# A change to a kernel

A Trainium2 kernel in raw Bass. Each change is traced through the code before it is run; then its result is given, and at the end why.

## The inputs

From the reference program:

~~~python
D_MODEL = 1024
BATCH = 1
SEQ = 256
DEPTH = 2
HEAD_DIM = 64
ROPE_THETA = 10000.0
A_Q_HEADS = 8
A_KV_HEADS = 2
A_WINDOW = 128
A_BLOCK = 128
B_Q_HEADS = 8
B_Q_RANK = 256
B_IDX_HEADS = 8
B_IDX_DIM = HEAD_DIM
B_TOPK_MAX = 256
B_QBLOCK = 128
C_HEADS = 16
C_BLOCK = 256
C_TOPK = 3
C_QCHUNK = 16
D_FF = 4 * D_MODEL
N_EVEN = (DEPTH + 1) // 2
N_ODD = DEPTH // 2
DN_ALPHA = (2 * DEPTH) ** 0.25
DN_BETA = (8 * DEPTH) ** -0.25
LN_EPS = 1e-5
RMS_EPS = 1e-6
AB_WIDTHS = (A_Q_HEADS * HEAD_DIM, A_KV_HEADS * HEAD_DIM, A_KV_HEADS * HEAD_DIM,
             B_Q_RANK, HEAD_DIM, HEAD_DIM, B_IDX_DIM, B_IDX_HEADS)
AB_IN_WIDTH = sum(AB_WIDTHS)
AB_MIX_WIDTH = (A_Q_HEADS + B_Q_HEADS) * HEAD_DIM
C_WIDTH = C_HEADS * HEAD_DIM
GRID_W = 64
NUM_MIXERS = 2
MIX_WIDTH = D_MODEL
A_HEADS = MIX_WIDTH // HEAD_DIM
A_WIN_ROWS = 8
A_WIN_COLS = 16
B_Q_HEADS_2 = MIX_WIDTH // HEAD_DIM
B_KV_HEADS = 4
B_QBLK = 128
ROPE_SECTION = HEAD_DIM // 2
PLE_DIM = 256
NORM_EPS = 1e-6
def setup_inputs(seed=0):
    out = dict(first_inputs(seed))
    for name, value in second_inputs(seed + 1).items():
        if name != "x":
            out[name + "_2"] = value
    return out
def setup_inputs(seed=0):
    import zlib
    import numpy as np
    out = dict(_drawn_inputs(seed))
    spreads = {}
    factors = {'ab_q_norm': 8.0,
     'ab_sinks': 8.0,
     'norm_g_2': 3.835,
     'a_rpb_2': 6.535,
     'b_q_norm_2': 8.0,
     'b_k_norm_2': 8.0,
     'ple_norm_g_2': 4.694}
    for name, (base, spread) in spreads.items():
        noise = np.random.default_rng([zlib.crc32(name.encode()), seed]).standard_normal(out[name].shape)
        drawn = base * np.exp(spread * noise) if base else spread * noise
        out[name] = __import__('jax').numpy.asarray(drawn.astype(out[name].dtype))
    for name, factor in factors.items():
        out[name] = (out[name] * factor).astype(out[name].dtype)
    return out
~~~

## The kernel

This version passes the check below. Parts that the changes do not touch are left out, as marked.

~~~python
from contextlib import ExitStack
import numpy as np
import concourse.bass as bass
from concourse import mybir
F32 = mybir.dt.float32
F32R = mybir.dt.float32r
BF16 = mybir.dt.bfloat16
I32 = mybir.dt.int32
U32 = mybir.dt.uint32
ALU = mybir.AluOpType
ACT = mybir.ActivationFunctionType
AX = mybir.AxisListType.X
P = 128
S = 256
T = S // P
D = 1024
KD = D // P
HD = 64
FF = 4 * D
N_SUB = 4
ALPHA = 4 ** 0.25
LN_EPS = 1e-5
RMS_EPS = 1e-6
SCALE = HD ** -0.5
MASKED = -1e30
PICKED = -3e38
GRID = 64
IW_SCALE = 8 ** -0.5 * HD ** -0.5
TWO_PI = 2 * np.pi
C1 = 6.28125
C2 = float(np.float32(np.round((TWO_PI - C1) * 2 ** 20) / 2 ** 20))
C3 = float(np.float32(TWO_PI - C1 - C2))
ROUND = 1.5 * 2 ** 23
RSQRT_MAGIC = float(0x5F3759DF)
TILE = 2048
ADA_ORDER = ((0, 0), (0, 1), (0, 2), (1, 0), (1, 1), (1, 2), (2, 0), (2, 1), (3, 0), (3, 1), (2, 2), (3, 2))
LATE = {(3, 0), (3, 1)}
BY_MATMUL = {(0, 0), (0, 1), (0, 2), (1, 0), (1, 1), (1, 2), (2, 2), (3, 2)}
RAW_SLOTS = 5
PAIRS_HELD = 3
BANDED = 4
HIGH_SLOTS = 3
UPDATED_BY_VECTOR = (1, 3)
TURNED_OUT = ("window", "sparse", "causal")
NORMED_BY_SCALAR = ("window",)
CONST = {}
_at = 0
for _name, _n in (("ident", P), ("ones", 1), ("sel", 2), ("four", 1), ("axcos", T * HD), ("axsin", T * HD), ("near", GRID),
                  ("causal", P), ("window", P), ("invf", HD), ("sign", HD)):
    CONST[_name] = (_at, _at + _n)
    _at += _n
N_CONST = _at
N_KEPT = CONST["causal"][0]
VEC_A = {"ada_b": 0, "c": 96}
N_VEC_A = 104
VEC_B = {"ln_g": 0, "ln_b": 32, "norm_g": 64, "ple_g": 80, "q_norm": 96}
N_VEC_B = 98
def constants():
    out = np.zeros((P, N_CONST), np.float32)
    def put(name, value):
        a, b = CONST[name]
        out[:, a:b] = value
    row = np.arange(P)[:, None]
    col = np.arange(P)[None, :]
    put("ident", np.eye(P))
    put("ones", 1.0)
    put("sel", np.stack([np.isin(np.arange(P), (32 * c, 64 + 32 * c)) for c in range(2)], 1))
    put("four", np.isin(np.arange(P), (0, 32, 64, 96))[:, None])
    put("causal", np.where(col <= row, 0.0, -MASKED))
    put("window", np.where(col > row, 0.0, -MASKED))
    inv = 10000.0 ** (-np.arange(0, HD, 2) / HD)
    put("invf", np.concatenate([inv, inv])[None, :])
# ... lines 73 to 84 left out
def make_plan(R):
    plan, tiles = [], []
    count = {"split": 0, "ada": 0, "sums": 0, "product": 0, "job": 0, "rows": 0, "cut": 0, "pair": 0, "index": 0, "gated": 0, "ssq": 0, "high": 0, "x": 0, "half": 0}
    cuts = {}
    uses = [0] * 8
# ... lines 90 to 94 left out
    def tick(name, n=1):
        count[name] += n
        return count[name]
    def rows():
        return tick("rows")
    def add(kind, **k):
        plan.append({"kind": kind, **k})
        return plan[-1]
    def banks(pairs=None):
        if pairs is None:
            b = 2 * (pair[0] % 2)
            pair[0] += 1
            pairs = (b, b + 1)
        got = [(b, uses[b]) for b in pairs]
        for b in pairs:
            uses[b] += 1
        return got
    def tile(view, kc, cols, kind, spare=False, look=2):
        tiles.append({"view": view, "kc": kc, "cols": cols, "kind": kind, "n": tick(kind) - 1, "spare": spare, "look": look,
                      "turned": 2 * sum(i["kind"] == "probs" for i in plan)})
        return tiles[-1]["n"]
    def again(n):
        t = next(t for t in tiles if t["kind"] == "split" and t["n"] == n)
        tiles.remove(t)
        tiles.append(t)
    def job(kind, pairs=None, **k):
        return add(kind, banks=banks(pairs), job=tick("job"), **k)
    def linear(w, c0, width, kc, lhs, end, between=None):
        return linears([(w, c0, width, kc, lhs, end)], between)[0]
    def opened(w, c0, width, kc, lhs, end, pairs=None):
        held, own = [], {}
        step = min(4, kc)
        v = w.rearrange("(k p) n -> p k n", p=P)
        def emit(h, ahead=None, ts=(0, 1), cut=None, spare=False, look=2, ends=True):
            if not held:
                held.extend(banks(pairs))
            if h not in own:
                own[h] = tile(v[:, h * step:(h + 1) * step, c0:c0 + width], step, width, "split", spare, look)
            elif ts == (1,):
                again(own[h])
            last = h == kc // step - 1
            it = add("tokens", tile=own[h], kc=step, width=width, lhs=lhs, off=h * step, banks=held, first=h == 0, last=last,
                     cut=cut or cuts[lhs][h], enter=h == 0, ahead_by=ahead, ts=ts)
            if 0 in ts:
                it["half"] = tick("half")
            if last and ends:
                it["end"] = end
                it["ends"] = ts if ends is True else ends
            return it
        return emit
    def evicted(*items):
        return [(b, used + 1) for it in items for b, used in it["banks"]]
    def linears(ofs, between=None):
# ... lines 148 to 168 left out
    def split_rows(src, chunks, dst, wait, affine=None, halves=(0, 1), turned=None, after=None, pairs=None):
        for half in halves:
            a = 4 * half
            n = min(4, chunks - a)
            nb = (n + 1) // 2
            if turned:
                it = turned[half]
                plan.append(it)
                it["kind"] = "turn_split"
            else:
                it = job("turn_split", pairs if chunks <= 4 else (4 + 2 * half, 5 + 2 * half), src=src, a=a, n=n, dst=dst,
                         wait=wait, affine=affine)
            if src == "x" and updated:
                it["updated"] = updated[half]
            it["banks"] = it["banks"][:nb]
            if nb == 1:
                uses[it["banks"][0][0] + 1] -= 1
            it["after"] = after or []
            it["high"] = tick("high")
            place = it["banks"][0][0] % 4
            it["emptied"] = cut_of.get(place, 0)
            tick("cut", nb)
            cut_of[place] = cut_of[(place + 1) % 4] = count["cut"]
            cuts[dst] = (count["cut"] if a == 0 else cuts[dst][0], count["cut"])
    def split_out(half, last):
        if half == 0:
            projected[0] = max(i["tile"] for i in plan if i["kind"] == "tokens" and i["lhs"] == "ht")
        add("split_out", a=4 * half, after=evicted(last), projected=projected[0], high=tick("high"))
        tick("cut", 2)
        cuts["ht"] = (count["cut"] if half == 0 else cuts["ht"][0], count["cut"])
    projected = [0]
    def gate_row(s, pairs=None):
        how, value = ada_end[s, 2]
        it = job("gate_row", pairs, s=s, how=how, after=value)
        summed[2] = it["job"]
        return it
    def turn(cols, slots, after, wait=0, shared=0, bank=7, engine="act"):
        return add("turn", cols=cols, slots=slots, after=after, wait=wait, shared=shared, engine=engine, banks=banks((bank,)), job=tick("job"))
    def turn_all(cols, slot, after, wait, places):
        got = []
        for i, b in enumerate(places):
            got.append(turn(cols[2 * i:2 * i + 2], (slot + 2 * i, slot + 2 * i + 1), after, wait, bank=b))
        return got
    def prepare(n):
        add("prepare", until=count["split"] - 1 + n)
    def attention(spec):
        g0 = count["pair"]
        tick("pair", len(spec) // 2)
        held = {}
        def scores(p, turned, pairs=(2, 3), late=False):
            mode, two = spec[2 * p][0], [i[1:] for i in spec[2 * p:2 * p + 2]]
            if p and mode in TURNED_OUT and not late:
                scale(p - 1)
            held[p] = add("scores", mode=mode, heads=two, g=g0 + p, p=p, banks=banks(pairs), after=evicted(*turned))
            if late:
                scale(p - 1)
        def scale(p):
            if "scaled" not in held[p]:
                add("scale", mode=held[p]["mode"], g=g0 + p, scores=held[p]["banks"])
                held[p]["scaled"] = True
        def probs(p):
            if held[p]["mode"] in TURNED_OUT:
                scale(p)
            add("probs", mode=held[p]["mode"], g=g0 + p, p=p, scores=held[p]["banks"], banks=banks((4, 5)))
        def values(p, after=()):
            return add("values", mode=held[p]["mode"], heads=held[p]["heads"], g=g0 + p, p=p, banks=banks((6,)), after=evicted(*after),
                       turned=evicted(next(i for i in plan if i["kind"] == "probs" and i["g"] == g0 + p)))
        return scores, probs, values
    def gated(half, col):
        return add("gated", half=half, col=col + half * 512, n=tick("gated", T))
    ada_end, ada_bank = {}, {}
    def ada_tiles(n, bank=None):
        first = count["ada"]
        tick("ada", n)
        for i in range(first, first + n):
            (s, part), k = ADA_ORDER[i // 4], i % 4
            w = R["ada_w"][s // 2, s % 2].rearrange("(k p) n -> p k n", p=P)
            view = w[:, 2 * k:2 * k + 2, part * D:(part + 1) * D]
            if (s, part) in BY_MATMUL:
                tile(view, 2, D, "product")
                if k == 0:
                    ada_bank[s, part] = banks((bank,))[0]
                it = add("ada_product", n=tiles[-1]["n"], s=s, part=part, k=2 * k, banks=[ada_bank[s, part]])
                if k == 3:
                    end = add("ada_rows", s=s, part=part, banks=[ada_bank[s, part]], products=it["n"] + 1, after=summed.get(part))
                    ada_end[s, part] = ("rows", evicted(end))
            else:
                tile(view, 2, D, "sums")
                it = add("ada_sum", n=tiles[-1]["n"], s=s, part=part, k=2 * k, after=summed.get(part) if k == 0 and (s, part) not in LATE else None)
                if k == 3:
                    ada_end[s, part] = ("sums", 2 * (it["n"] + 1))
    def columns(s, part, pairs=None):
        how, value = ada_end[s, part]
        bk = banks(pairs)
        for b, _ in bk[1:]:
            uses[b] -= 1
        it = add("columns", s=s, part=part, how=how, after=value, banks=bk[:1], job=tick("job"))
        summed[part] = it["job"]
        if part == 1:
            add("affine", s=s)
    def mlp(layer, end):
# ... lines 270 to 274 left out
        def ended(it, bk):
            it["end"] = "hidden"
            it["high"] = tick("high")
            it["emptied"] = max(cut_of.get(b, 0) for b, _ in bk)
            tick("cut", 2)
            for b, _ in bk:
                cut_of[b] = count["cut"]
        def entered(s):
            bk = banks((0, 1))
            two = [tile(w1[:, :, h * 256:(h + 1) * 256], KD, 256, "split") for h in range(2)]
            def part(t, h):
                if t:
                    again(two[h])
                it = add("up_tokens", tile=two[h], h=h, t=t, banks=bk, cut=cuts["ht", t], ahead_by=2 * t if h else 1)
                if t == 0:
                    it["half"] = tick("half")
                if h:
                    it["end"] = "biased"
# ... lines 293 to 368 left out
    def norm_ln(s, t):
        rows_of[s, t] = add("ln", s=s, t=t, rows=rows())
    def across(s, t, places, engines):
        for half in range(2):
# ... lines 373 to 384 left out
    def last_tiles(s):
        y[0](1, 2, ts=(0,))
        y[1](1, 1, ts=(0,), spare=True)
        norm_ln(s, 0)
        y[0](1, 2, ts=(1,))
        y[1](1, 1, ts=(1,))
# ... lines 391 to 406 left out
    def norm_rms(i):
        add("rms", ssq=count["ssq"], i=i)
    def x_rows(gain, half):
        split_rows("x", KD, "ht", 0, ("vec", gain), halves=(half,))
    tick("ada", 8)
    def early_product(part, half, k, bank):
        w = R["ada_w"][0, 0].rearrange("(k p) n -> p k n", p=P)
        a = part * D + 512 * half
        tile(w[:, k:k + 4, a:a + 512], 4, 512, "product")
        if k == 0:
            early_bank[part, half] = banks((bank,))
        early_rows[part, half] = add("early_product", n=tiles[-1]["n"], part=part, half=half, k=k, banks=early_bank[part, half])
    def early_columns(part, half, bank):
        add("early_columns", part=part, half=half, first=half == part == 0, after=evicted(early_rows[part, half]), banks=banks((bank,)),
            job=tick("job"))
# ... lines 422 to 470 left out
    scores, probs, values = attention([("window", h // 2, h % 2, 4 + h // 4, 640 + HD * (h // 4), h) for h in range(8)]
                                      + [("sparse", 8 + h // 2, h % 2, 6, 1088, 8 + h) for h in range(8)])
    def index(p, pairs):
        add("index", heads=[(12 + p, half, 7, 2 * p + half) for half in range(2)], p=p, banks=banks(pairs),
            after=evicted(*key_turned, *biq_turned))
# ... lines 476 to 506 left out
    o_last = values(3)
# ... lines 508 to 511 left out
    scores(5, [], right, late=True)
# ... lines 513 to 529 left out
    o_last = values(7)
# ... lines 531 to 538 left out
    scores, probs, values = attention([("causal", h // 2, h % 2, 8 + h // 2, 2048 + HD * h, h) for h in range(16)])
    turned = {}
    def roped(it, c0):
        add("rope", what=[(c0, 8, None, HD)], rows=rows(), after=evicted(it))
        return count["rows"]
    def turn_pair(p, items, wait):
        turned[p] = turn([P * p, D + P * p], (p, 8 + p), evicted(*items), wait)
    pair[0] = 0
    q0 = halves(q[0], 2, True, (0, 1))
# ... lines 548 to 572 left out
    v1 = v[1](1)
    o_last = values(3)
    turn_pair(4, (q1, k1), qk_rows)
    turn_pair(5, (q1, k1), qk_rows)
    scores(4, [turned[4]])
    split_out(0, o_last)
    turn_pair(6, (q1, k1), qk_rows)
    scores(5, [turned[5]]), probs(4)
    turn_pair(7, (q1, k1), qk_rows)
    y = [opened(R["c_w_out"][0], n * 512, 512, KD, "ht", ("y_ln", n, 2), (2 * n, 2 * n + 1)) for n in range(2)]
    y[0](0, 1, ts=(0,))
    scores(6, [turned[6]]), values(4, (v1,)), probs(5)
    scores(7, [turned[7]]), values(5), probs(6)
    y[0](0, 1, ts=(1,))
    values(6), probs(7)
    y[1](0, 1, ts=(0,), look=4)
    o_last = values(7)
    split_out(1, o_last)
    y[1](0, 2, ts=(1,))
    last_tiles(2)
    mlp(1, None)
    def out_rows(i, steps, col):
        w = R[("a" if i == 0 else "b") + "_w_out_2"][0]
        y = [opened(w, n * 512, 512, KD, "ht", ("y_rms", n), (2 * n, 2 * n + 1)) for n in range(2)]
        def split(half):
            rows_of_half = first_gated if i == 0 and half == 0 else gated(half, col)
            split_rows("o", KD, "ht", 0, halves=(half,), after=("gated", rows_of_half["n"]))
        steps(y, split)
        for n in range(2):
            it = y[n](1, 2)
            updated[n] = ("bank", evicted(it))
            if n == 0:
                if i == 0:
                    add("axial_tables")
                split_rows(("p", i), 2, "plt", 0, halves=(0,))
            tick("ssq", 2)
        x_rows(VEC_B["ple_g"] + KD * i, 0)
        linear(R["ple_w_proj_2"][i], 0, 512, 2, "plt", ("tok", 0, 0.5, 512))["ahead_by"] = 2
        x_rows(VEC_B["ple_g"] + KD * i, 1)
        linear(R["ple_w_proj_2"][i], 512, 512, 2, "plt", ("tok", 512, 0.5, 512))["ahead_by"] = 2
        norm_rms(2 * i + 1)
        for n in range(2):
            between = (lambda: x_rows(VEC_B["norm_g"] + KD, 0)) if n and i == 0 else None
            it = linear(R["ple_w_gate_2"][i], n * 512, 512, KD, "ht", ("ple", n, 2 * i + 1), between=between)
# ... lines 617 to 623 left out
    scores, probs, values = attention([("near", h // 2, h % 2, 8 + h // 2, 2048 + HD * h, h) for h in range(16)])
# ... lines 625 to 662 left out
    def after_near(y, split):
        scores(7, [turned[7]])
        split(0)
        values(5), probs(6)
        g[1](1, 1)
        values(6), probs(7)
        y[0](0, 2)
        values(7)
        y[1](0, 1, ts=(0,))
        split(1)
        y[1](0, 2, ts=(1,))
    out_rows(0, after_near, 3 * D)
    w = R["b_w_in_2"][0]
    def second_half():
        x_rows(VEC_B["norm_g"] + KD, 1)
        norm_rms(2)
# ... lines 679 to 684 left out
    q1(0, 2)
    add("k_rope", what=[(1024, 4, 2560, HD)], rows=rows(), after=evicted(kv))
    key_rows = count["rows"]
    g = [opened(w, (3 + j) * 512, 512, KD, "ht", ("silu", (3 + j) * 512, (2, 1), 512, j), (0, 1)) for j in range(2)]
    scores, probs, values = attention([("full", h // 2, h % 2, 8 + h // 4, 1280 + HD * (h // 4), h) for h in range(16)])
    q1 = q1(1, 2)
    add("q_rope", what=[(0, 8, None, HD)], half=0, rows=rows(), after=evicted(q0))
    q0_rows = count["rows"]
    q1["squares"] = 1
    add("q_scale", half=0)
    def turn_two(p):
        first = p < 4
        turned[p] = turned[p + 1] = turn([P * p, P * (p + 1)], (p, p + 1), evicted(q0 if first else q1), q0_rows if first else q1_rows,
                                         shared=1 if first else 2)
    g[0](0)
    key_turned = [turn([2560 + P * (j + i) for i in range(2)], (8 + j, 9 + j), evicted(kv), key_rows, bank=6 + j // 2) for j in (0, 2)]
    turn_two(0)
    add("q_rope", what=[(512, 8, None, HD)], half=1, rows=rows(), after=evicted(q1))
    q1_rows = count["rows"]
    g[0](1)
    scores(0, key_turned + [turned[0]])
    add("q_scale", half=1)
    turn_two(2)
    g[1](0)
    scores(1, []), probs(0)
    g[1](1)
    scores(2, [turned[2]]), values(0, (kv,)), probs(1)
    turn_two(4)
    scores(3, [], (0, 1)), values(1), probs(2)
    turn_two(6)
    scores(4, [turned[4]]), values(2), probs(3)
    scores(5, [], (0, 1)), values(3), probs(4)
    def after_full(y, split):
        split(0)
        scores(6, [turned[6]]), values(4), probs(5)
        y[0](0, 1, ts=(0,))
        scores(7, []), values(5), probs(6)
        values(6), probs(7)
        y[0](0, 1, ts=(1,))
        values(7)
        y[1](0, 1, ts=(0,))
        split(1)
        y[1](0, 2, ts=(1,))
    out_rows(1, after_full, 1536)
    add("final", ssq=count["ssq"], rows=tick("rows", 2))
    ordered = [i for i in plan if i["kind"] not in ("ada_sum", "ada_product", "ada_rows", "affine", "columns")]
    for it, after in zip(ordered, ordered[1:]):
        if "tile" in it and it["kind"] != "evict":
            late = after["kind"] in ("turn_split", "ln", "index", "turn_rows")
            it["ahead"] = it["tile"] + (1 if late else 2) if it.get("ahead_by") is None else it["tile"] + it["ahead_by"]
    assert count["ada"] == 12 * N_SUB
    split = [t for t in tiles if t["kind"] == "split"]
    products = [t for t in tiles if t["kind"] == "product"]
    for i, t in enumerate(products[4:8]):
        t["apart"] = i
    given = [products[:4] + split[:1] + products[4:5] + split[1:2] + products[5:8] + split[2:3], 3]
    for t in tiles:
        if t in products[:8]:
# ... lines 743 to 756 left out
    for i, t in enumerate(tiles):
        t["turn"] = i
    held, filled = [None] * RAW_SLOTS, [0] * RAW_SLOTS
    for t in order:
        if "apart" in t:
            t["slot"], t["full"], t["old"] = RAW_SLOTS + t["apart"], 16, None
            continue
        slot = min(range(RAW_SLOTS), key=lambda i: (held[i]["turn"] if held[i] else -1, i))
        filled[slot] += 1
        t["slot"], t["full"], t["old"] = slot, 16 * filled[slot], held[slot]
        held[slot] = t
    return plan, order, split, [t for t in tiles if t["kind"] == "sums"], [t for t in tiles if t["kind"] == "product"]
def block_kernel(nc, R, out, toeplitz):
    plan, order, split, sum_tiles, product_tiles = make_plan(R)
    p_after = [2 * (max(i["g"] for i in plan if i["kind"] == "probs" and i["mode"] == mode) + 1) for mode in ("near", "full")]
    with ExitStack() as ctx:
        def sb(name, shape, dt=F32):
            return ctx.enter_context(nc.sbuf_tensor(name, shape, dt))
        def sem(name):
            return ctx.enter_context(nc.semaphore(name))
# ... lines 777 to 782 left out
        tok = sb("tok", [P, T, 4 * D])
# ... lines 784 to 787 left out
        full = sb("full", [P, 4, 512])
        probs = sb("probs", [P, 2, 2, T, S])
# ... lines 790 to 792 left out
        tmp_b = sb("tmp_b", [P, 512])
# ... lines 794 to 811 left out
        sums = sb("sums", [P, PAIRS_HELD, T, 2])
        rs = sb("rs", [P, PAIRS_HELD, T, 2])
# ... lines 814 to 818 left out
        def over(owner, offset, name, shape, dt=F32):
            return nc.alloc_sbuf_tensor_at(name, shape, dt, offset=nc.lookup_mloc(owner).addr + offset)
# ... lines 821 to 846 left out
        bank = [ctx.enter_context(nc.psum_tensor(f"bank{b}", [P, 512], F32)) for b in range(8)]
# ... lines 848 to 868 left out
        bank_free = [sem(f"bank_free{b}") for b in range(8)]
# ... lines 870 to 877 left out
        silu_ready = sem("silu_ready")
        early_affine = sem("early_affine")
        affine_ready = sem("affine_ready")
        resid_done = sem("resid_done")
        first_rows = sem("first_rows")
        x_ready = sem("x_ready")
        rms_ready = sem("rms_ready")
        ssq_ready = sem("ssq_ready")
        tanh_ready = sem("tanh_ready")
        angle_ready = sem("angle_ready")
        sin_ready = sem("sin_ready")
        scores_ready = sem("scores_ready")
        negmax_ready = sem("negmax_ready")
        band_ready = sem("band_ready")
        probs_ready = sem("probs_ready")
        probs_turned = sem("probs_turned")
        head_out = sem("head_out")
        sums_turned = sem("sums_turned")
        normed = sem("normed")
        gate_done = sem("gate_done")
        index_scores = sem("index_scores")
        index_used = sem("index_used")
        mask_ready = sem("mask_ready")
        act_step = sem("act_step")
        dve_step = sem("dve_step")
        pool_step = sem("pool_step")
        def const(name):
            a, b = CONST[name]
            return consts[:, a:b] if b <= N_KEPT else early_consts[:, a - N_KEPT:b - N_KEPT]
        ident = const("ident")
        sources = {"x": x, "xhat": u, "o": u}
        def raw_tile(t):
            if "apart" in t:
                return tok[:, t["apart"] // 2, TILE * (t["apart"] % 2):TILE * (t["apart"] % 2 + 1)]
            return raw[:, t["slot"], 0:t["kc"] * t["cols"]]
        def split_parts(n):
            t = split[n]
            size = t["kc"] * t["cols"]
            high = w_spare if t["spare"] else w_hi[:, t["high"], :]
            return high[:, 0:size], w_lo[:, t["slot"], 0:size]
        def views(n):
            return [v.rearrange("p (k n) -> p k n", k=split[n]["kc"]) for v in split_parts(n)]
        def source(it, t, c):
            if it["src"] == "cq":
                return tok[:, t, 768 + c * P:768 + (c + 1) * P]
            if it["src"][0] == "p":
                return p_rows[:, t, c * P:(c + 1) * P]
            return sources[it["src"]][:, t, c * P:(c + 1) * P]
        out_turned = u[:, :, :].rearrange("p t d -> p (t d)").rearrange("p (c s) -> p c s", c=KD)
        def sums_of(it):
            return (late_sum if (it["s"], it["part"]) in LATE else ada_sum)[:, it["part"], :]
        def came(engine, it, t):
            if t == 0:
                engine.wait_ge(half_done, it["half"])
            else:
                engine.wait_ge(tile_done, it["tile"] + 1)
        def rope_products(ops, q, ta, tb, nh, cos, sin, groups, half):
            heads_of = "p (h d) -> p h d"
            ops.tensor_tensor(ta.rearrange(heads_of, h=nh), q, cos.unsqueeze(1).broadcast_to([P, nh, HD]),
                              ALU.mult)
            for a in range(2):
                qv = q.rearrange("p h (g a d) -> p h g a d", g=groups, a=2)[:, :, :, 1 - a, :]
                tv = tb.rearrange("p (h g a d) -> p h g a d", h=nh, g=groups, a=2)[:, :, :, a, :]
                sv = sin.rearrange("p (g a d) -> p g a d", g=groups, a=2)[:, :, a, :].unsqueeze(1).broadcast_to([P, nh, groups, half])
                if groups == 1:
                    qv, tv, sv = qv[:, :, 0, :], tv[:, :, 0, :], sv[:, :, 0, :]
                ins = ops.tensor_tensor(tv, qv, sv, ALU.mult)
            return ins
        pool_steps = [0]
        def parts(it):
            return (plt_hi, plt_lo) if it["dst"] == "plt" else (ht_hi, ht_lo)
        def head_cols(mode, t):
            return P * (t + 1) if mode in ("causal", "window", "sparse", "index") else S
        def turned_blocks(mode):
            return [(k, t) for k in range(T) for t in range(T) if P * k < head_cols(mode, t)]
        def turned_view(mode, p2):
            n = P * len(turned_blocks(mode))
            return probs_t[:, p2, :, :].rearrange("p b s -> p (b s)")[:, 0:n], n
# ... lines 956 to 958 left out
            def vectors():
                sp.dma_start(vec[:, :], R["vectors"]).then_inc(vec_in, 16)
                sp.dma_start(consts[:, :], R["consts"][:, 0:N_KEPT]).then_inc(const_in, 16)
            def early():
                sp.dma_start(early_consts[:, :], R["consts"][:, N_KEPT:N_CONST]).then_inc(early_in, 16)
# ... lines 964 to 1006 left out
            def gate_bias(s):
                pool.dma_start(gate_row[:, :], R["ada_b"][s // 2, s % 2, 2 * D:3 * D].partition_broadcast(P)).then_inc(gate_in, 16)
# ... lines 1009 to 1057 left out
        def _(act):
            steps = [0]
            def link(ins):
                steps[0] += 1
                ins.then_inc(act_step, 1)
                act.wait_ge(act_step, steps[0])
            highs = [0]
            def split_high(until):
                for n in range(highs[0], min(until + 1, len(split))):
                    high_part(n)
                highs[0] = max(highs[0], until + 1)
            def high_part(n):
                t = split[n]
                act.wait_ge(raw_in[t["slot"]], t["full"])
                if t["prior"] is not None:
                    act.wait_ge(tile_done, t["prior"] + 1)
                if t["spare"]:
                    act.wait_ge(probs_turned, t["turned"])
                nc.scalar.activation(split_parts(n)[0], raw_tile(t), ACT.Copy).then_inc(high_done, 1)
            def squares(t, n):
                nc.scalar.activation(junk[:, :], x[:, t, n * 512:(n + 1) * 512], ACT.Square,
                                     accum_out=ssq[:, t, n:n + 1]).then_inc(ssq_ready, 1)
                squared[0] += 1
                act.wait_ge(ssq_ready, squared[0])
# ... lines 1082 to 1087 left out
            for it in plan:
# ... lines 1089 to 1249 left out
                elif kind == "split_out":
# ... lines 1251 to 1253 left out
                    a = it["a"]
                    nc.scalar.activation(ht_hi[:, a:a + 2, :], out_turned[:, a:a + 2, :], ACT.Copy).then_inc(high_copied, 1)
                elif kind == "values" and it["mode"] in TURNED_OUT:
                    b, _ = it["banks"][0]
                    act.wait_ge(head_out, 2 * it["g"] + 2)
                    nc.scalar.activation(out_turned[:, it["heads"][0][4] // 2, :], bank[b][:, 0:S], ACT.Copy).then_inc(bank_free[b], 1)
                elif kind == "scale" and it["mode"] in NORMED_BY_SCALAR:
                    g = it["g"]
# ... lines 1262 to 1267 left out
                elif kind == "probs":
                    g = it["g"]
                    for j in range(2):
                        b, _ = it["banks"][j]
                        act.wait_ge(probs_turned, 2 * g + j + 1)
                        if g >= 1:
                            act.wait_ge(head_out, 2 * g + j - 1)
                        dst, n = turned_view(it["mode"], j)
                        nc.scalar.activation(dst, bank[b][:, 0:n], ACT.Copy).then_inc(bank_free[b], 1)
        @block.tensor
        def _(pe):
            def enter(banks):
                for b, used in banks:
                    if used:
                        pe.wait_ge(bank_free[b], used)
            for it in plan:
# ... lines 1284 to 1448 left out
                elif kind == "hidden":
# ... lines 1450 to 1455 left out
                    for c in range(2):
                        dst = bank[b][:, c * S:(c + 1) * S]
                        for k in range(KD):
                            if c == 0 and k == 4:
                                pe.wait_ge(split_done, it["cut"][1])
                            cols = slice(c * P, (c + 1) * P)
                            nc.tensor.matmul(dst, lo[:, k, cols], ht_hi[:, k, :], start=k == 0, stop=False)
                            nc.tensor.matmul(dst, hi[:, k, cols], ht_lo[:, k, :], start=False, stop=False)
                            mm = nc.tensor.matmul(dst, hi[:, k, cols], ht_hi[:, k, :], start=False, stop=k == KD - 1)
                    mm.then_inc(tile_done, 1)
                elif kind in ("scores", "index"):
                    mode = it.get("mode", "index")
                    enter(it["after"])
                    enter(it["banks"])
                    if mode == "sparse":
                        pe.wait_ge(mask_ready, 1)
                    for t in range(T):
                        m = head_cols(mode, t)
                        masks = {"causal": [(t * P, maskb[:, 2, :])],
                                 "window": [(0, maskb[:, 2 - t:3, :].rearrange("p a n -> p (a n)"))],
                                 "sparse": [(0, smask[:, t, 0:m])]}.get(mode, [])
                        done = []
                        for j in range(2):
                            qc, half, kc = it["heads"][j][0:3]
                            part = slice(half * HD, (half + 1) * HD)
                            b, _ = it["banks"][j]
                            done.append(nc.tensor.matmul(bank[b][:, t * S:t * S + m], qkt[part, qc, t * P:(t + 1) * P],
                                                         qkt[part, kc, 0:m], start=True, stop=not masks))
                        for j in range(2):
                            b, _ = it["banks"][j]
                            for o, mask in masks:
                                done[j] = nc.tensor.matmul(bank[b][:, t * S + o:t * S + m], maskb[:, 0, :], mask, start=False, stop=True)
                    for mm in done:
                        mm.then_inc(index_scores if mode == "index" else scores_ready, 1)
                elif kind == "probs":
                    mode, g = it["mode"], it["g"]
                    enter(it["banks"])
                    for j in range(2):
                        b, _ = it["banks"][j]
                        if mode == "near":
                            pe.wait_ge(probs_ready, 2 * it["p"] + j + 1)
                        elif mode in TURNED_OUT:
                            pe.wait_ge(normed, 2 * g + j + 1)
                        else:
                            s, used = it["scores"][j]
                            pe.wait_ge(bank_free[s], used + 1)
                        for i, (k, t) in enumerate(turned_blocks(mode)):
                            mm = nc.tensor.transpose(bank[b][:, i * P:(i + 1) * P], probs[:, g % 2, j, t, k * P:(k + 1) * P], ident)
                        mm.then_inc(probs_turned, 1)
                elif kind == "values":
                    mode = it["mode"]
                    blocks = turned_blocks(mode)
                    enter(it["after"])
                    enter(it["banks"])
                    b, _ = it["banks"][0]
                    if mode in TURNED_OUT:
                        for s, used in it["turned"]:
                            pe.wait_ge(bank_free[s], used)
                        for k in range(T):
                            t0 = next(t for t in range(T) if (k, t) in blocks)
                            i = blocks.index((k, t0))
                            for j in range(2):
                                v = it["heads"][j][3]
                                mm = nc.tensor.matmul(bank[b][j * HD:(j + 1) * HD, t0 * P:T * P], tok[:, k, v:v + HD],
                                                      probs_t[:, j, i:i + T - t0, :].rearrange("p b s -> p (b s)"),
                                                      start=k == 0, stop=k == T - 1)
                                if k == T - 1:
                                    mm.then_inc(head_out, 1)
                        continue
                    for j in range(2):
                        s, used = it["turned"][j]
                        pe.wait_ge(bank_free[s], used)
                        v = it["heads"][j][3]
                        for t in range(T):
                            o = t * P + j * HD
                            nk = head_cols(mode, t) // P
                            for k in range(nk):
                                i = blocks.index((k, t))
                                mm = nc.tensor.matmul(bank[b][:, o:o + HD], probs_t[:, j, i, :], tok[:, k, v:v + HD],
                                                      start=k == 0, stop=k == nk - 1)
                        mm.then_inc(head_out, 1)
        @block.vector
        def _(dve):
            steps = [0]
            def link(ins):
                steps[0] += 1
                ins.then_inc(dve_step, 1)
                dve.wait_ge(dve_step, steps[0])
            def affine(at):
                shift, scale = mod[:, at, 0:KD], mod[:, at, KD:2 * KD]
                g = vec[:, N_VEC_A + KD * (at - 1):N_VEC_A + KD * at]
                lb = vec[:, N_VEC_A + 32 + KD * (at - 1):N_VEC_A + 32 + KD * at]
                link(nc.vector.scalar_tensor_tensor(aff[:, at, 0, :], scale, 1.0, g, ALU.add, ALU.mult))
                link(nc.vector.scalar_tensor_tensor(aff[:, at, 1, :], scale, 1.0, lb, ALU.add, ALU.mult))
                nc.vector.tensor_tensor(aff[:, at, 1, :], aff[:, at, 1, :], shift, ALU.add).then_inc(affine_ready, 1)
                dve.wait_ge(affine_ready, at)
            lows = [0]
            def split_low(until):
                for n in range(lows[0], min(until + 1, len(split))):
                    weight_low(n)
                lows[0] = max(lows[0], until + 1)
            def weight_low(n):
                hi, lo = split_parts(n)
                dve.wait_ge(high_done, n + 1)
                nc.vector.tensor_tensor(lo, raw_tile(split[n]), hi.bitcast(F32), ALU.subtract).then_inc(low_done, 1)
            cuts = [0]
            def low_part(lo, v, hi):
                nc.vector.tensor_tensor(lo, v, hi.bitcast(F32), ALU.subtract).then_inc(split_done, 1)
                cuts[0] += 1
            def rsqrt(v, n):
                y, a, b = rstd[:, 0:n], small[:, 1, 0:n], small[:, 2, 0:n]
                link(nc.vector.tensor_scalar(bits[:, 0:n], v.bitcast(U32), 1, None, ALU.logical_shift_right))
                link(nc.vector.tensor_scalar(y.bitcast(U32), bits[:, 0:n], -1.0, RSQRT_MAGIC, ALU.mult, ALU.add))
                for _ in range(3):
                    link(nc.vector.tensor_tensor(a, y, y, ALU.mult))
                    link(nc.vector.scalar_tensor_tensor(b, a, -0.5, v, ALU.mult, ALU.mult))
                    link(nc.vector.scalar_tensor_tensor(y, b, 1.5, y, ALU.add, ALU.mult))
            def rsqrt_one(y, v):
                t = small[:, 1, 0:1]
                link(nc.vector.tensor_scalar(bits[:, 0:1], v.bitcast(U32), 1, None, ALU.logical_shift_right))
                link(nc.vector.tensor_scalar(y.bitcast(U32), bits[:, 0:1], -1.0, RSQRT_MAGIC, ALU.mult, ALU.add))
                for less in (3.0, 12.0, 768.0):
                    link(nc.vector.scalar_tensor_tensor(t, y, v, y, ALU.mult, ALU.mult))
                    link(nc.vector.scalar_tensor_tensor(y, t, -less, y, ALU.add, ALU.mult))
                link(nc.vector.tensor_scalar(y, y, -1.0 / 8192, None, ALU.mult))
# ... lines 1581 to 1600 left out
            def projected(it):
                for b, used in it["after"]:
                    dve.wait_ge(bank_free[b], used)
# ... lines 1604 to 1630 left out
            for it in plan:
# ... lines 1632 to 1865 left out
                        link(nc.vector.tensor_reduce(q_sum[:, t, :], q_square[:, it["half"], t, :].rearrange("p (h d) -> p h d", h=8), AX, ALU.add))
# ... lines 1867 to 1932 left out
                elif kind == "scores":
                    mode, g = it["mode"], it["g"]
                    r = g % PAIRS_HELD
                    for j in range(2):
                        b, used = it["banks"][j]
                        hh = it["heads"][j][4]
                        dve.wait_ge(scores_ready, 2 * g + j + 1)
                        least = nmx[:, r, :, j]
# ... lines 1941 to 1958 left out
                    if mode == "window":
                        link(ins)
                        hh = it["heads"][0][4]
                        least = nmx[:, r, :, :]
                        nc.vector.tensor_tensor(least, least, sinks[:, 1, hh:hh + 2].unsqueeze(1).broadcast_to([P, T, 2]), ALU.min)\
                            .then_inc(band_ready, 1)
                elif kind == "split_out":
                    dve.wait_ge(tile_done, it["projected"] + 1)
                    for b, used in it["after"]:
                        dve.wait_ge(bank_free[b], used)
                    a = it["a"]
                    link(nc.vector.tensor_copy(ht_hi[:, a + 2:a + 4, :], out_turned[:, a + 2:a + 4, :]))
                    low_part(ht_lo[:, a + 2:a + 4, :], out_turned[:, a + 2:a + 4, :], ht_hi[:, a + 2:a + 4, :])
                    dve.wait_ge(high_copied, it["high"])
                    low_part(ht_lo[:, a:a + 2, :], out_turned[:, a:a + 2, :], ht_hi[:, a:a + 2, :])
                elif kind == "scale":
                    mode, g = it["mode"], it["g"]
                    r = g % PAIRS_HELD
                    for b, used in it["scores"]:
                        dve.wait_ge(bank_free[b], used + 1)
                    if mode == "window":
                        link(nc.vector.tensor_tensor(sums[:, r, :, :], sums[:, r, :, :], sink_exp[:, r, :, :], ALU.add))
                    nc.vector.reciprocal(rs[:, r, :, :], sums[:, r, :, :]).then_inc(sums_turned, 1)
                    if mode in NORMED_BY_SCALAR:
                        continue
                    dve.wait_ge(sums_turned, g + 1)
                    for j in range(2):
                        for t in range(T):
                            rows = probs[:, g % 2, j, t, 0:head_cols(mode, t)]
                            ins = nc.vector.tensor_scalar(rows, rows, rs[:, r, t, j:j + 1], None, ALU.mult)
                        ins.then_inc(normed, 1)
                elif kind == "values" and it["mode"] not in TURNED_OUT:
                    mode, g = it["mode"], it["g"]
                    r = g % PAIRS_HELD
                    b, used = it["banks"][0]
                    hh = it["heads"][0][4]
                    link(nc.vector.reciprocal(rs[:, r, :, :], sums[:, r, :, :]))
                    dve.wait_ge(head_out, 2 * g + 2)
                    o = u[:, :, hh * HD:(hh + 2) * HD].rearrange("p t (h d) -> p t h d", h=2)
                    nc.vector.tensor_tensor(o, bank[b][:, 0:T * P].rearrange("p (t h d) -> p t h d", t=T, h=2),
                                            rs[:, r, :, :].unsqueeze(3).broadcast_to([P, T, 2, HD]), ALU.mult).then_inc(bank_free[b], 1)
                    dve.wait_ge(bank_free[b], used + 1)
                elif kind == "gated":
                    for t in range(T):
                        o = u[:, t, it["half"] * 512:(it["half"] + 1) * 512]
                        nc.vector.tensor_tensor(o, o, tok[:, t, it["col"]:it["col"] + 512], ALU.mult).then_inc(gate_done, 1)
_INS = ["x", "ab_w_in", "ab_w_uq", "ab_w_uiq", "ab_sinks", "ab_w_out", "c_w_in", "c_w_out",
        "ada_w", "ada_b", "ln_g", "ln_b", "mlp_w1", "mlp_w2", "p_2", "a_w_in_2", "a_rpb_2", "a_w_out_2",
        "b_w_in_2", "b_q_norm_2", "b_k_norm_2", "b_w_out_2", "ple_w_gate_2", "ple_w_proj_2", "final_norm_g_2"]
def kernel(**inputs):
# ... lines 2009 to 2015 left out
    for name in _INS:
        a = np.ascontiguousarray(inputs[name])
        arrays[f"in_{name}"] = a
        rows[name] = nc.dram_tensor(f"in_{name}", a.shape, mybir.dt.from_np(a.dtype), kind="ExternalInput").ap()
    arrays["in_vectors"] = np.ascontiguousarray(vectors.T)
    rows["vectors"] = nc.dram_tensor("in_vectors", (P, N_VEC_A + N_VEC_B + T), F32, kind="ExternalInput").ap()
    arrays["in_consts"] = constants()
    rows["consts"] = nc.dram_tensor("in_consts", (P, N_CONST), F32, kind="ExternalInput").ap()
    out = nc.dram_tensor("out_0", (1, S, D), F32, kind="ExternalOutput").ap()
    toeplitz = nc.dram_tensor("toeplitz", (2, 16, 6, 128), F32, kind="Internal")
# ... lines 2026 to 2029 left out
~~~

## The check

Each version is built for the chip and then run in the instruction-level simulator with its race detector on. The run must end, and the outputs must be finite and agree with the reference within bounds. A version can fail by a data race, a semaphore race, a deadlock, NaN or inf, wrong values, a read of memory that it has not written, or a refusal by the build. The simulator fills memory that was never written with NaN and refuses most reads of bytes that still belong to an earlier tile.

## Change 1, to the kernel above

~~~diff
--- before.py
+++ after.py
@@ -43,6 +43,8 @@
 UPDATED_BY_VECTOR = (1, 3)
 TURNED_OUT = ("window", "sparse", "causal")
 NORMED_BY_SCALAR = ("window",)
+GATED_OUT = ("full",)
+GATE_COL = {"full": 1536}
 CONST = {}
 _at = 0
 for _name, _n in (("ident", P), ("ones", 1), ("sel", 2), ("four", 1), ("axcos", T * HD), ("axsin", T * HD), ("near", GRID),
@@ -229,9 +231,13 @@
         def probs(p):
             if held[p]["mode"] in TURNED_OUT:
                 scale(p)
+            if held[p]["mode"] in GATED_OUT:
+                add("scale_gate", mode=held[p]["mode"], g=g0 + p, p=p, scores=held[p]["banks"], heads=held[p]["heads"])
             add("probs", mode=held[p]["mode"], g=g0 + p, p=p, scores=held[p]["banks"], banks=banks((4, 5)))
+        def gate_bank(p):
+            return banks((7,)) if held[p]["mode"] in GATED_OUT else None
         def values(p, after=()):
-            return add("values", mode=held[p]["mode"], heads=held[p]["heads"], g=g0 + p, p=p, banks=banks((6,)), after=evicted(*after),
+            return add("values", mode=held[p]["mode"], heads=held[p]["heads"], g=g0 + p, p=p, gate=gate_bank(p), banks=banks((6,)), after=evicted(*after),
                        turned=evicted(next(i for i in plan if i["kind"] == "probs" and i["g"] == g0 + p)))
         return scores, probs, values
     def gated(half, col):
@@ -595,6 +601,9 @@
         w = R[("a" if i == 0 else "b") + "_w_out_2"][0]
         y = [opened(w, n * 512, 512, KD, "ht", ("y_rms", n), (2 * n, 2 * n + 1)) for n in range(2)]
         def split(half):
+            if i:
+                split_out(half, o_last[half])
+                return
             rows_of_half = first_gated if i == 0 and half == 0 else gated(half, col)
             split_rows("o", KD, "ht", 0, halves=(half,), after=("gated", rows_of_half["n"]))
         steps(y, split)
@@ -713,7 +722,9 @@
     scores(3, [], (0, 1)), values(1), probs(2)
     turn_two(6)
     scores(4, [turned[4]]), values(2), probs(3)
-    scores(5, [], (0, 1)), values(3), probs(4)
+    scores(5, [], (0, 1))
+    o_last = {0: values(3)}
+    probs(4)
     def after_full(y, split):
         split(0)
         scores(6, [turned[6]]), values(4), probs(5)
@@ -721,7 +732,7 @@
         scores(7, []), values(5), probs(6)
         values(6), probs(7)
         y[0](0, 1, ts=(1,))
-        values(7)
+        o_last[1] = values(7)
         y[1](0, 1, ts=(0,))
         split(1)
         y[1](0, 2, ts=(1,))
@@ -893,6 +904,8 @@
         probs_turned = sem("probs_turned")
         head_out = sem("head_out")
         sums_turned = sem("sums_turned")
+        gates_scaled = sem("gates_scaled")
+        gates_turned = sem("gates_turned")
         normed = sem("normed")
         gate_done = sem("gate_done")
         index_scores = sem("index_scores")
@@ -1508,7 +1521,14 @@
                     enter(it["after"])
                     enter(it["banks"])
                     b, _ = it["banks"][0]
-                    if mode in TURNED_OUT:
+                    if mode in GATED_OUT:
+                        pe.wait_ge(gates_scaled, it["p"] + 1)
+                        enter(it["gate"])
+                        col = GATE_COL[mode] + P * it["p"]
+                        for t in range(T):
+                            mm = nc.tensor.transpose(bank[it["gate"][0][0]][:, t * P:(t + 1) * P], tok[:, t, col:col + P], ident)
+                        mm.then_inc(gates_turned, 1)
+                    if mode in TURNED_OUT or mode in GATED_OUT:
                         for s, used in it["turned"]:
                             pe.wait_ge(bank_free[s], used)
                         for k in range(T):
@@ -1987,6 +2007,23 @@
                             rows = probs[:, g % 2, j, t, 0:head_cols(mode, t)]
                             ins = nc.vector.tensor_scalar(rows, rows, rs[:, r, t, j:j + 1], None, ALU.mult)
                         ins.then_inc(normed, 1)
+                elif kind == "scale_gate":
+                    g, col = it["g"], GATE_COL[it["mode"]] + P * it["p"]
+                    r = g % PAIRS_HELD
+                    for b, used in it["scores"]:
+                        dve.wait_ge(bank_free[b], used + 1)
+                    link(nc.vector.reciprocal(rs[:, r, :, :], sums[:, r, :, :]))
+                    two = tok[:, :, col:col + P].rearrange("p t (h d) -> p t h d", h=2)
+                    nc.vector.tensor_tensor(two, two, rs[:, r, :, :].unsqueeze(3).broadcast_to([P, T, 2, HD]), ALU.mult).then_inc(gates_scaled, 1)
+                elif kind == "values" and it["mode"] in GATED_OUT:
+                    b, used = it["banks"][0]
+                    dve.wait_ge(gates_turned, it["p"] + 1)
+                    gate, (turned_in, n) = tmp_b[:, 0:S], it["gate"][0]
+                    nc.vector.tensor_copy(gate, bank[turned_in][:, 0:S]).then_inc(bank_free[turned_in], 1)
+                    dve.wait_ge(bank_free[turned_in], n + 1)
+                    dve.wait_ge(head_out, 2 * it["g"] + 2)
+                    nc.vector.tensor_tensor(out_turned[:, it["heads"][0][4] // 2, :], bank[b][:, 0:S], gate, ALU.mult).then_inc(bank_free[b], 1)
+                    dve.wait_ge(bank_free[b], used + 1)
                 elif kind == "values" and it["mode"] not in TURNED_OUT:
                     mode, g = it["mode"], it["g"]
                     r = g % PAIRS_HELD
~~~

### Trace

1. The diff, hunk by hunk.
- Constants: `GATED_OUT = ("full",)` and `GATE_COL = {"full": 1536}`.
- `attention`: for "full", `probs(p)` first adds a `scale_gate` item. `values(p)` reserves bank 7 as `gate`, as well as bank 6.
- `out_rows`: for i = 1, `split` becomes `split_out(half, o_last[half])`. This drops the `gated` item and the `turn_split` job on banks 4 to 7.
- The plan for "full": `o_last = {0: values(3)}`, then `o_last[1] = values(7)`.
- Two new semaphores, `gates_scaled` and `gates_turned`.
- PE `values`: transposes `tok[:, t, col:col + P]` into bank 7, then takes the turned-output matmul path.
- DVE: a new `scale_gate` branch (`rs`, `sums`, `tok`) and a new `values` branch (`tmp_b`, `out_turned`, banks 6 and 7).

2. Plan-time names. `split` is nested in `out_rows` and reads the `o_last` of `make_plan`, which becomes a dict before `out_rows(1, after_full, 1536)`. `o_last[1] = values(7)` is an item assignment, so it makes no local. `split(0)` needs key 0, set before the call; `split(1)` follows `o_last[1]`. With i = 0 the new return is skipped. `gate_bank` returns None for the other modes, and only branches guarded by `GATED_OUT` read `it["gate"]`. Names close.

3. Indices. Four attentions of 8 pairs each give "full" g = 24 to 31 with p = 0 to 7. The gate columns are 1536 + 128p: 1536 for p = 0, 2048 for p = 4, 2432 to 2560 for p = 7. The old product multiplied `u[:, t, half*512...]` by `tok` at `1536 + half*512`, so head h met column 1536 + 64h; the new code agrees. The transpose puts head j, dimension d at partition 64j + d and token at t*128 + s. The values matmul writes `bank[b][j * HD:(j + 1) * HD, t0 * P:T * P]`, the same layout. `out_turned[:, p, :]` takes 256 columns, chunk p of 8.

4. The matmul branch for "full". `turned_blocks` gives (0,0), (0,1), (1,0), (1,1). For k = 0, i = 0; for k = 1, i = 2; t0 = 0 in both. Each matmul streams 256 columns of `probs_t[:, j, i:i+2, :]` against a 64-column `tok` weight. Does j = 1 with `start` wipe j = 0? The outputs are partitions 0–63 and 64–127. The Trainium skill's PSUM page states that the first matmul clears bits over its bank only in the quadrants written, so quadrants 0–1 and 2–3 are separate groups. `head_out` still rises twice per pair, so ACT's `2 * g + j - 1` keeps its meaning.

5. Normalization. `probs` for "full" were already transposed unscaled, waiting on `bank_free[s], used + 1`. The divisor used to be applied at eviction through `rs[:, r, t, j]`. It is now applied to the gate by the same `[P, T, 2, HD]` broadcast. Each gate column is scaled once, since each p has one `scale_gate`. (values × gate × 1/sum) is the same product.

6. `sums` and `rs` lifetimes. `scale_gate` waits on `bank_free[b], used + 1` for both score banks, the same event that `scale` relies on for the sums. `link` orders the reciprocal before the product. Can the exponentials of p = 3 overwrite slot r of p = 0 first? `scale_gate(0)` stands in `probs(0)`, and the `scores(3)` item comes later on DVE, so its negmax follows the linked reciprocal. For p = 6 against 3: `probs(3)` precedes `scores(6)`. For 7 against 4: `probs(4)` precedes `scores(7)`. No slot is overwritten early.

7. Gate writers. g[0] supplies columns 1536–2048 and both its halves come before `scores(0)`; g[1] ends before `scores(2)`, while `scale_gate(4)` comes after `scores(5)`. The silu eviction is left out, so its writing engine is not printed. The old `gated` branch had no wait of its own. In the new code, DVE and ACT order both carry: the score banks' release comes from an exponential later in ACT's plan than the silu item, and DVE has passed linked steps since. The printed lines show no read before the write.

8. Bank 7. It is also used by `turn_two` (default bank) and by the second of `key_turned`. `uses[7]` counts all of them in plan order, and `enter(it["gate"])` waits for the previous release. p = 0 follows `turn_two(0)`, `turn_two(2)` and a key turn; p = 1 follows `turn_two(4)`. DVE reads after `gates_turned >= p + 1`, releases with the copy, and waits `n + 1`. No second user can increment before that release, so the count has one meaning. Later x splits on banks 6 and 7 draw the same `uses`. Bank 6 is read only after `head_out >= 2g + 2`.

9. Operand legality. The copy reads PSUM into SBUF. The final product has one PSUM input (bank 6) and one SBUF input (`gate`), within the rule of one PSUM tensor input. The transposes are F32 128×128 with `ident`, as for `probs`. Two semaphores and no buffer are added.

10. `tmp_b`: could another engine be using it? It is 512 wide, which suits rope scratch for 8 heads; its users are in lines left out (rope partly). The last rope item is `q_rope` half 1, followed in the plan by the DVE `q_scale` half 1, and both precede `values(0)`. The waits there are unprinted. Among DVE's own uses, pair p + 1's copy follows the wait `bank_free[b], used + 1` of pair p, and `gate` is read after the `n + 1` wait. This stays a residual risk with no printed fault.

11. `split_out` in place of the transposes. For half 0, `after` is bank 6's release by `values(3)`, an increment attached to DVE's write of chunk 3; chunks 0–2 were each waited for earlier. DVE's `split_out` prints that wait; ACT's (lines 1251–1253) is left out, so its order rests on unseen lines. `projected` covers every `ht` token tile through g[1](1), so `ht` is not overwritten while read. Each `split_out` adds two `split_done`, matched by `tick("cut", 2)`, so `y[0](0, 1)` waits for the right count. Half 1 covers chunks 4–7 after `values(7)`.

12. Removed items. `gated` for "full" was the last user of its counter. The dropped `turn_split` takes its `job`, `cut`, `high` and bank ticks with it at plan time, so all counts stay consistent. `cut_of` then refers to older cuts, which is harmless because `split_out` stages nothing in `full`. The y calls after it have explicit `ahead_by`.

13. Cycle check. `scale_gate(p)` waits for exponentials of an earlier plan item. PE `values(p)` waits for `scale_gate(p)` and earlier bank 7 users. DVE `values(p)` waits for PE of the same item, which needs nothing later from DVE. `split_out` waits for earlier tiles and evictions. Every edge points backwards in the plan, so no cycle forms.

14. Weighing. Layout, counts, banks and lifetimes agree. The riskiest new access is the DVE write of `tmp_b`; its ordering within DVE closes with `dve.wait_ge(bank_free[turned_in], n + 1)` and the final bank 6 wait, and the rope side rests on waits in lines left out. ACT's read of DVE-written `out_turned` is the second. The forecast is a pass.

Verdict before the run: it passes the check (chance of passing: 79 in 100).

### Result

The version passed the check. It also gave the right result on a Trainium2 chip.

## Why change 1 passed

A near version failed with a data race:

~~~text
PsumBankConflict: PSUM bank conflict (core 0): DVE READ(bank6) and the earlier PE WRITE(bank6) both use PSUM bank 6, partitions 0-31, and nothing orders them: the earlier instruction is PE instruction #4737 and engine DVE is only synchronized with PE instructions through #4734.
Prior Instruction I-7997 :  PE Matmult out=[dt.float32@bank6_set:[[512, 64], [1, 256]]] in=[dt.float32@probs_t_set+256:[[1024, 128], [1, 256]], dt.float32@tok_set+5376:[[8192, 128], [1, 64]]] start_tensor_calc=False stop_tensor_calc=True tile_size=(128, 64) tile_position=(0, 0)  update:S[head_out]++1
[cut]
~~~

From that version to this one:

~~~diff
--- before.py
+++ after.py
@@ -235,6 +235,8 @@
                 add("scale_gate", mode=held[p]["mode"], g=g0 + p, p=p, scores=held[p]["banks"], heads=held[p]["heads"])
             add("probs", mode=held[p]["mode"], g=g0 + p, p=p, scores=held[p]["banks"], banks=banks((4, 5)))
+        def gate_bank(p):
+            return banks((7,)) if held[p]["mode"] in GATED_OUT else None
         def values(p, after=()):
-            return add("values", mode=held[p]["mode"], heads=held[p]["heads"], g=g0 + p, p=p, gate=GATE_COL.get(held[p]["mode"]), banks=banks((6,)), after=evicted(*after),
+            return add("values", mode=held[p]["mode"], heads=held[p]["heads"], g=g0 + p, p=p, gate=gate_bank(p), banks=banks((6,)), after=evicted(*after),
                        turned=evicted(next(i for i in plan if i["kind"] == "probs" and i["g"] == g0 + p)))
         return scores, probs, values
@@ -1522,7 +1524,8 @@
                     if mode in GATED_OUT:
                         pe.wait_ge(gates_scaled, it["p"] + 1)
-                        col = it["gate"] + P * it["p"]
+                        enter(it["gate"])
+                        col = GATE_COL[mode] + P * it["p"]
                         for t in range(T):
-                            mm = nc.tensor.transpose(bank[b][:, S + t * P:S + (t + 1) * P], tok[:, t, col:col + P], ident)
+                            mm = nc.tensor.transpose(bank[it["gate"][0][0]][:, t * P:(t + 1) * P], tok[:, t, col:col + P], ident)
                         mm.then_inc(gates_turned, 1)
                     if mode in TURNED_OUT or mode in GATED_OUT:
@@ -2016,6 +2019,7 @@
                     b, used = it["banks"][0]
                     dve.wait_ge(gates_turned, it["p"] + 1)
-                    gate = tmp_b[:, 0:S]
-                    link(nc.vector.tensor_copy(gate, bank[b][:, S:2 * S]))
+                    gate, (turned_in, n) = tmp_b[:, 0:S], it["gate"][0]
+                    nc.vector.tensor_copy(gate, bank[turned_in][:, 0:S]).then_inc(bank_free[turned_in], 1)
+                    dve.wait_ge(bank_free[turned_in], n + 1)
                     dve.wait_ge(head_out, 2 * it["g"] + 2)
                     nc.vector.tensor_tensor(out_turned[:, it["heads"][0][4] // 2, :], bank[b][:, 0:S], gate, ALU.mult).then_inc(bank_free[b], 1)
~~~

The change is safest or weakest where the turned gate sits while PE works on the same pair. For one `values` item PE writes the gate transposes, signals `gates_turned`, and goes on to the value matmuls into bank 6 with no wait for DVE's copy; DVE copies the gate out after `gates_turned` alone, before it waits for `head_out`. So the copy can overlap the matmuls. What keeps this legal is `gate_bank(p)`, which returns `banks((7,))`: the copy reads bank 7 while PE writes bank 6.

The near version put the gate in columns S to 2S of bank 6 itself, `bank[b][:, S + t * P:S + (t + 1) * P]`. The message names a DVE READ of bank 6 against a PE Matmult writing 256 columns of bank 6 that carries `update:S[head_out]++1`, with DVE synchronized only through PE #4734, against #4737. The columns differ, the bank does not. The message does not print the DVE instruction; `tensor_copy(gate, bank[b][:, S:2 * S])`, which precedes the `head_out` wait, is the likely one.

The deciding rule is the PSUM page's: guard by bank and quadrant, not by address. In the passing version `enter(it["gate"])` and `.then_inc(bank_free[turned_in], 1)` also order bank 7's reuse, and the final product reads bank 6 only after `head_out` reaches 2g + 2.

The trace in hindsight. Step 8 decided it: bank 7 released by the copy, bank 6 read only after `head_out`. It did not say that the copy overlaps the matmuls into bank 6, which is why a separate bank is needed.

Step 12 holds: the i = 1 calls of `gated` came last in plan order, so dropping them leaves the counts of the i = 0 calls as they were.

Step 10 (`tmp_b`), step 7 (the silu writer) and step 11 (ACT's wait in `split_out`) rested on left-out lines; the pass settles them for the simulator, and the right result came on the chip as well.

To carry over. When a transposed operand is staged in PSUM and copied out while PE runs on into the accumulation it serves, check that the staging bank differs from the accumulation bank, since disjoint columns of one bank and quadrant still collide.
